# A change to a kernel

A Trainium2 kernel in Tile. Each change is traced through the code before it is run; then its result is given, and at the end why.

## The inputs

From the reference program:

~~~python
D_MODEL = 1024
BATCH = 1
SEQ = 1024
DEPTH = 2
GRID_W = 64
CTX_LEN = 256
N_ATT_HEADS = 4
ATT_HEAD_DIM = 64
ATT_V_DIM = 2 * ATT_HEAD_DIM
QK_WIDTH = N_ATT_HEADS * 2 * ATT_HEAD_DIM
ATT_WIDTH = N_ATT_HEADS * ATT_V_DIM
CONV_WIDTH = D_MODEL // 4
CONV_WIDTH_K = 3
FOURIER_WIDTH = D_MODEL // 4
FOURIER_GROUPS = 4
FOURIER_GROUP_DIM = FOURIER_WIDTH // FOURIER_GROUPS
MIX_WIDTH = ATT_WIDTH + CONV_WIDTH + FOURIER_WIDTH
IN_WIDTH = 2 * QK_WIDTH + ATT_WIDTH + 3 * CONV_WIDTH + FOURIER_WIDTH
SPLITS = (QK_WIDTH, 2 * QK_WIDTH, 2 * QK_WIDTH + ATT_WIDTH,
          2 * QK_WIDTH + ATT_WIDTH + CONV_WIDTH,
          2 * QK_WIDTH + ATT_WIDTH + 2 * CONV_WIDTH,
          2 * QK_WIDTH + ATT_WIDTH + 3 * CONV_WIDTH)
D_FF = 4 * D_MODEL
Q_BLOCK = 128
ROPE_BASE = 10000.0
LN_EPS = 1e-5
RMS_EPS = 1e-5
DEEPNORM_ALPHA = (2 * DEPTH) ** 0.25
DEEPNORM_BETA = (8 * DEPTH) ** -0.25
kernel_name = "hymba_diffattn_conv_fnet_deepnorm_trunk"
def setup_inputs(seed: int = 0) -> dict:
    key = jax.random.key(seed)
    ks = jax.random.split(key, 20)
    f32 = jnp.float32
    D = D_MODEL
    x = jax.random.normal(ks[0], (BATCH, SEQ, D), f32)
    c = jax.random.normal(ks[1], (BATCH, D), f32)
    ctx = jax.random.normal(ks[2], (BATCH, CTX_LEN, D), f32)
    c_ctx = jax.random.normal(ks[3], (D,), f32)
    w_mod = jax.random.normal(ks[4], (DEPTH, D, 6 * D), f32) * D ** -0.5
    b_mod = jax.random.normal(ks[5], (DEPTH, 6 * D), f32) * 0.02
    col_scale = jnp.ones((IN_WIDTH,), f32).at[2 * QK_WIDTH:2 * QK_WIDTH + ATT_WIDTH].set(DEEPNORM_BETA)
    w_in = jax.random.normal(ks[6], (DEPTH, D, IN_WIDTH), f32) * D ** -0.5 * col_scale
    diff_lambda = jax.random.normal(ks[7], (DEPTH, 4, ATT_HEAD_DIM), f32) * 0.1
    subln_w = 1.0 + 0.02 * jax.random.normal(ks[8], (DEPTH, ATT_V_DIM), f32)
    conv_w = jax.random.normal(ks[9], (DEPTH, CONV_WIDTH_K, CONV_WIDTH), f32) * CONV_WIDTH_K ** -0.5
    conv_b = jax.random.normal(ks[10], (DEPTH, CONV_WIDTH), f32) * 0.02
    w_out = jax.random.normal(ks[11], (DEPTH, MIX_WIDTH, D), f32) * MIX_WIDTH ** -0.5 * DEEPNORM_BETA
    ln1_g = 1.0 + 0.02 * jax.random.normal(ks[12], (DEPTH, D), f32)
    ln1_b = 0.02 * jax.random.normal(ks[13], (DEPTH, D), f32)
    w_up = jax.random.normal(ks[14], (DEPTH, D, D_FF), f32) * D ** -0.5 * DEEPNORM_BETA
    w_down = jax.random.normal(ks[15], (DEPTH, D_FF, D), f32) * D_FF ** -0.5 * DEEPNORM_BETA
    ln2_g = 1.0 + 0.02 * jax.random.normal(ks[16], (DEPTH, D), f32)
    ln2_b = 0.02 * jax.random.normal(ks[17], (DEPTH, D), f32)
    return {"x": x, "c": c, "ctx": ctx, "c_ctx": c_ctx, "w_mod": w_mod, "b_mod": b_mod,
            "w_in": w_in, "diff_lambda": diff_lambda, "subln_w": subln_w, "conv_w": conv_w,
            "conv_b": conv_b, "w_out": w_out, "ln1_g": ln1_g, "ln1_b": ln1_b, "w_up": w_up,
            "w_down": w_down, "ln2_g": ln2_g, "ln2_b": ln2_b}
def setup_inputs(seed=0):
    import zlib
    import numpy as np
    out = dict(_drawn_inputs(seed))
    spreads = {}
    factors = {'b_mod': 2.808, 'diff_lambda': 3.539, 'subln_w': 8.0, 'conv_b': 8.0}
    for name, (base, spread) in spreads.items():
        noise = np.random.default_rng([zlib.crc32(name.encode()), seed]).standard_normal(out[name].shape)
        drawn = base * np.exp(spread * noise) if base else spread * noise
        out[name] = __import__('jax').numpy.asarray(drawn.astype(out[name].dtype))
    for name, factor in factors.items():
        out[name] = (out[name] * factor).astype(out[name].dtype)
    return out
~~~

## The kernel

This version passes the check below. Parts that the changes do not touch are left out, as marked.

~~~python
import math
import numpy as np
import concourse.bacc as bacc
import concourse.bass as bass
import concourse.tile as tile
from concourse import mybir
from concourse.bass_utils import run_bass_kernel_spmd
F32 = mybir.dt.float32
F32R = mybir.dt.float32r
AF = mybir.ActivationFunctionType
ALU = mybir.AluOpType
AX = mybir.AxisListType
PSUM = bass.MemoryType.PSUM
DRAM = bass.MemoryType.DRAM
D = 1024
SEQ = 1024
CTX = 256
TOK = SEQ + CTX
DEPTH = 2
NH = 4
FF = 4096
KT = D // 128
NFF = FF // 128
ALPHA = (2 * DEPTH) ** 0.25
SCALE = 64 ** -0.5
LN_EPS = 1e-5
RMS_EPS = 1e-5
Q0, K0, U0, GB0, GC0, FB0 = 0, 4, 8, 10, 12, 14
REST = [(0, 2), (0, 3), (0, 4), (0, 5), (1, 0), (1, 1), (1, 2), (1, 3), (1, 4), (1, 5)]
NREST0 = 6
WQ = 2
BG = 4
SQ = 'scalar'
def host_layout(a):
    a = {k: np.asarray(v) for k, v in a.items()}
    xa = np.concatenate([a["x"][0], a["ctx"][0]], axis=0)
    o = {}
    o["xn"] = xa
    o["xT"] = xa.T.reshape(KT, 128, TOK)
    o["cT"] = np.stack([a["c"][0], a["c_ctx"]], 0).reshape(2, KT, 128).transpose(2, 1, 0)
    wm = a["w_mod"]
    o["wm01"] = wm[0][:, :2048].reshape(KT, 128, 2, KT, 128).transpose(3, 1, 0, 2, 4)
    o["wmr"] = np.stack([wm[l][:, c * D:(c + 1) * D].reshape(KT, 128, D).transpose(1, 0, 2)
                         for l, c in REST])
    o["bmc"] = a["b_mod"].reshape(2, 6, KT, 128).transpose(3, 0, 1, 2)
    o["bmr"] = a["b_mod"].reshape(2, 6, D)
    wi = a["w_in"]
    cols = [0, 128, 256, 384, 512, 640, 768, 896, 1536, 1664, 1792, 1920, 2048, 2176, 2304, 2432]
    o["wi"] = np.stack([np.stack([wi[l][:, c:c + 128].reshape(KT, 128, 128).transpose(1, 0, 2)
                                  for c in cols]) for l in range(2)])
    o["wv"] = wi[:, :, 1024:1536].reshape(2, KT, 128, 2, 256).transpose(0, 3, 2, 1, 4)
    o["wo"] = a["w_out"].reshape(2, KT, 128, D)
    o["wu"] = a["w_up"].reshape(2, KT, 128, NFF, 128).transpose(0, 3, 2, 1, 4)
    o["wd"] = a["w_down"].reshape(2, NFF, 128, D)
    cw = np.concatenate([a["conv_w"], a["conv_b"][:, None]], axis=1)
    o["cw"] = cw.reshape(2, 4, 2, 128).transpose(3, 0, 2, 1)
    ln = np.stack([a["ln1_g"], a["ln1_b"], a["ln2_g"], a["ln2_b"]], 1)
    o["lnr"] = ln
    o["lnc"] = ln.reshape(2, 4, KT, 128).transpose(3, 0, 1, 2)
    o["sub"] = a["subln_w"].T
    o["dl"] = a["diff_lambda"].reshape(1, 512)
    return {k: np.ascontiguousarray(v) for k, v in o.items()}
def const_arrays():
    o = {}
# ... lines 65 to 70 left out
    d = p % 64
    ang = (pos[d // 32] * inv[d % 16][:, None]).astype(np.float32).astype(np.float64)
    o["rc"] = np.cos(ang)
    o["rs"] = np.sin(ang) * np.where(d % 32 < 16, -1.0, 1.0)[:, None]
    i = np.arange(64)
    th = 2 * np.pi * ((i[:, None] * i[None]) % 64) / 64
    c = np.kron(np.eye(2), np.cos(th))
    s = np.kron(np.eye(2), np.sin(th))
    o["dm"] = np.stack([np.concatenate([c, -s], 1), np.concatenate([s, c], 1),
                        np.concatenate([-s, -c], 1)], 1)
    tr = (8 * np.arange(128)[None, :] + np.arange(8)[:, None]).reshape(-1)
    ph = 2 * np.pi * ((p[:, None] * tr[None]) % 1024) / 1024
    tc = (2 * np.arange(128)[None, :] + np.arange(2)[:, None]).reshape(-1)
    pc = 2 * np.pi * ((p[:, None] * tc[None]) % 256) / 256
    o["dc"] = np.concatenate([np.cos(ph) / 256, np.cos(pc) / 128], 1)
    o["ds"] = np.concatenate([np.sin(ph) / 256, np.sin(pc) / 128], 1)
    o["id"] = np.eye(128)
    o["f4"] = np.array([[1, 0], [0, 1], [1, 0], [0, 1]])
    return {k: np.ascontiguousarray(v.astype(np.float32)) for k, v in o.items()}
def chunks(n):
    out = []
    c = 0
    while c < n:
        out.append((c, min(512, n - c)))
        c += 512
    return out
class Prog:
    def __init__(self, nc, tc, a, out, pools):
        self.nc, self.tc, self.a, self.out = nc, tc, a, out
        self.cp, self.sp, self.pp, self.dp = pools
        self.n = 0
        self.wsrc, self.wrdy = [], []
        self.WQ = 2
        self.sq = getattr(nc, SQ)
        self.bg = []
    def nm(self, s):
        self.n += 1
        return f"{s}_{self.n}"
    def s5(self, dt=F32, shape=(128, 1280)):
        return self.sp.tile(list(shape), dt, tag="s5", bufs=self.N5, name=self.nm("a"))
    def s4(self, dt=F32, shape=(128, 1024)):
        return self.sp.tile(list(shape), dt, tag="s4", bufs=self.N4, name=self.nm("b"))
    def sm(self, shape, dt=F32, bufs=4, tag=None):
        tag = tag or "sm" + "x".join(map(str, shape))
        return self.cp.tile(list(shape), dt, tag=tag, bufs=bufs, name=self.nm("c"))
    def cst(self, shape, dt=F32):
        n = self.nm("k")
        return self.cp.tile(list(shape), dt, tag=n, bufs=1, name=n)
    def p3(self):
        t = self.pp.tile([128, 3, 512], F32, tag="p3", bufs=2, name=self.nm("p"))
        return t.rearrange("p a b -> p (a b)")
    def p1(self):
        return self.pp.tile([128, 512], F32, tag="p1", bufs=2, name=self.nm("q"))
    def dr(self, shape, dt=F32):
        n = self.nm("d")
        return self.dp.tile(list(shape), dt, tag=n, bufs=1, name=n)
    def load(self, dst, src):
        if dst.dtype == F32R:
            dst = dst.bitcast(F32)
        self.nc.sync.dma_start(dst, src)
    def store(self, dst, src):
        if src.dtype == F32R:
            src = src.bitcast(F32)
        self.sq.dma_start(dst, src)
    def lo(self, out, x, hi, eng=None):
        (eng or self.nc.vector).tensor_tensor(out, x, hi, op=ALU.subtract)
    def mm3(self, out, lh, ll, rh, rl, start, stop):
        mm = self.nc.tensor.matmul
        mm(out, lh, rh, start=start, stop=False)
        mm(out, lh, rl, start=False, stop=False)
        mm(out, ll, rh, start=False, stop=stop)
    def wq_push(self, src, shape, los=None):
        self.wsrc.append((src, shape, los))
    def wq_fill(self, depth):
        while self.wsrc and len(self.wrdy) < depth:
            src, shape, los = self.wsrc.pop(0)
            self.wrdy.append(self.wblock(src, shape, los=los))
    def wget(self):
        self.wq_fill(1)
        return self.wrdy.pop(0)
    def run_bg(self, n):
        while n > 0 and self.bg:
            try:
                n -= next(self.bg[0])
            except StopIteration:
                self.bg.pop(0)
    def flush_bg(self):
        while self.bg:
            self.run_bg(1)
# ... lines 160 to 211 left out
        ps = self.p1()
        for kt in range(KT):
# ... lines 214 to 218 left out
        pt = self.p1()
# ... lines 220 to 225 left out
    def mod_rest(self, idx):
# ... lines 227 to 231 left out
        for kt in range(KT):
            w = self.sp.tile([128, 1024], F32, tag="mw", bufs=2, name=self.nm("w"))
# ... lines 234 to 244 left out
        for v in vecs:
            hi = self.s4(F32R)
            lo = self.s4(F32R)
            nc.scalar.copy(hi, acc[v])
            self.lo(lo, acc[v], hi)
            yield 1
            if ch in (2, 5):
                row = self.s4(F32, [1, 1024])
                br = self.s4(F32, [1, 1024])
                self.load(br, self.a["bmr"][l, ch:ch + 1])
                for n in range(2):
                    ps = self.p1()
                    sl = slice(512 * n, 512 * n + 512)
                    nc.tensor.matmul(ps, self.ones, hi[:, sl], start=True, stop=False)
                    nc.tensor.matmul(ps, self.ones, lo[:, sl], start=False, stop=True)
                    nc.vector.tensor_tensor(row[:, sl], ps[0:1], br[:, sl], op=ALU.add)
                g = self.dr([1, 1024])
                self.store(g, row)
                self.grow[(l, ch, v)] = g
            else:
                ps = self.p1()
                for ct in range(KT):
                    sl = slice(128 * ct, 128 * ct + 128)
                    o = ps[:, 2 * ct:2 * ct + 2]
                    nc.tensor.matmul(o, hi[:, sl], self.ones[:, 0:2], start=True, stop=False)
                    nc.tensor.matmul(o, lo[:, sl], self.ones[:, 0:2], start=False, stop=True)
                pv = ps[:, 0:16].rearrange("p (k two) -> p k two", two=2)[:, :, 0]
                if ch in (1, 4):
                    nc.vector.scalar_tensor_tensor(self.modc[:, l, ch, v], pv, 1.0, self.bmc[:, l, ch],
                                                   op0=ALU.add, op1=ALU.add)
                else:
                    nc.vector.tensor_tensor(self.modc[:, l, ch, v], pv, self.bmc[:, l, ch], op=ALU.add)
            yield 0
    def fold(self, l, which, lc, ch, vecs):
        nc = self.nc
        A = self.cst([128, 2, KT])
        B = self.cst([128, 2, KT])
        for v in vecs:
            nc.vector.tensor_tensor(A[:, v], self.lnc[:, lc, which], self.modc[:, l, ch + 1, v], op=ALU.mult)
            nc.vector.tensor_tensor(B[:, v], self.lnc[:, lc, which + 1], self.modc[:, l, ch + 1, v], op=ALU.mult)
            nc.vector.tensor_tensor(B[:, v], B[:, v], self.modc[:, l, ch, v], op=ALU.add)
        return A, B
    def first_xmod(self):
        nc = self.nc
        X = []
        self.wq_push(self.a["wi"][0, FB0], [128, KT, 128])
        self.wq_push(self.a["wi"][0, FB0 + 1], [128, KT, 128])
        W, ps = [], []
        def part(kt):
            for b in range(2):
                for c, w in chunks(TOK):
                    self.mm3(ps[b][:, c:c + w], W[b][0][:, kt], W[b][1][:, kt], X[kt][0][:, c:c + w],
                             X[kt][1][:, c:c + w], kt == 0, kt == KT - 1)
        for kt in range(KT):
            x = self.s5()
            self.mod_first(kt)
            self.load(x, self.a["xT"][kt])
            for v, sl in ((0, slice(0, SEQ)), (1, slice(SEQ, TOK))):
                nc.vector.tensor_scalar(x[:, sl], x[:, sl], self.modc[:, 0, 1, v, kt:kt + 1],
                                        self.modc[:, 0, 0, v, kt:kt + 1], op0=ALU.mult, op1=ALU.add)
            hi = self.s5(F32R)
            lo = self.s5(F32R)
            nc.scalar.copy(hi, x)
            self.lo(lo, x, hi, nc.gpsimd)
            X.append((hi, lo))
            if kt == 1:
                W = [self.wget(), self.wget()]
# ... lines 312 to 314 left out
        part(KT - 1)
        return X, ps
    def wblock(self, src, shape, eng=None, los=None):
        raw = self.s4(F32, shape)
        self.load(raw, src)
        hi = self.s4(F32R, shape)
        lo = (los or self.s4)(F32R, shape)
        self.nc.scalar.copy(hi, raw)
        self.lo(lo, raw, hi, eng)
        return hi, lo
    def proj(self, X, n, bg=0):
        wh, wl = self.wget()
        self.wq_fill(self.WQ)
        ps = self.p3()
        for c, w in chunks(n):
            if bg:
                self.run_bg(1)
            for kt in range(KT):
                xh, xl = X[kt]
                self.mm3(ps[:, c:c + w], wh[:, kt], wl[:, kt], xh[:, c:c + w], xl[:, c:c + w],
                         kt == 0, kt == KT - 1)
        return ps
    def qk(self, ps, n, h, key):
        nc = self.nc
        x = self.s5()
        if key == "q":
            nc.scalar.mul(x[:, :n], ps[:, :n], SCALE)
        else:
            nc.scalar.copy(x[:, :n], ps[:, :n])
        sh = self.s4()
        nc.vector.stream_shuffle(sh, x[:, :SEQ], [i ^ 16 for i in range(32)])
# ... lines 346 to 349 left out
        lo = self.s5(F32R)
        nc.scalar.copy(hi[:, :n], x[:, :n])
        self.lo(lo[:, :n], x[:, :n], hi[:, :n])
        dh = self.dr([128, TOK])
        dl = self.dr([128, TOK])
        self.store(dh[:, :n], hi[:, :n])
        self.store(dl[:, :n], lo[:, :n])
        self.qkd[(key, h)] = (dh, dl)
    def vproj(self, X, l, pair):
        nc = self.nc
        w = [self.wget(), self.wget()]
        self.wq_fill(self.WQ)
        for t in range(TOK // 128):
            ps = self.p1()
            sl = slice(128 * t, 128 * t + 128)
            for kt in range(KT):
                xh, xl = X[kt]
                wh, wl = w[kt // 4]
                self.mm3(ps[:, :256], xh[:, sl], xl[:, sl], wh[:, kt % 4], wl[:, kt % 4],
                         kt == 0, kt == KT - 1)
            if t % 2 == 0:
                v = self.s4(F32R, [128, 2, 2, 256])
            nc.scalar.copy(v[:, 0, t % 2], ps[:, :256])
            self.lo(v[:, 1, t % 2], ps[:, :256], v[:, 0, t % 2])
            if t % 2:
                for i in range(2):
                    self.store(self.Vd[pair][i][:, t - 1:t + 1], v[:, i])
            yield
    def mt_store(self, kt, hi, lo, n):
        g, i = self.MTG[kt]
        self.store(self.MT[g][0][i, :, :n], hi[:, :n])
        self.store(self.MT[g][1][i, :, :n], lo[:, :n])
    def mix_out(self, x, kt, n):
        hi = self.s5(F32R)
        lo = self.s5(F32R)
        self.nc.scalar.copy(hi[:, :n], x[:, :n])
        self.lo(lo[:, :n], x[:, :n], hi[:, :n])
        self.mt_store(kt, hi, lo, n)
    def conv_u(self, X, n):
        z = self.s5()
        ps = self.proj(X, n)
        self.nc.scalar.copy(z[:, :n], ps[:, :n])
        return z
    def conv_gc(self, X, l, b, n, z):
        nc = self.nc
        ps = self.proj(X, n)
        nc.vector.tensor_tensor(z[:, :n], ps[:, :n], z[:, :n], op=ALU.mult)
        y = self.s5()
        c = self.cw[:, l, b]
        nc.vector.tensor_scalar(y[:, :n], z[:, :n], c[:, 1:2], c[:, 3:4], op0=ALU.mult, op1=ALU.add)
        for s, e in ((0, SEQ), (SEQ, n)):
            if e > s:
                nc.vector.scalar_tensor_tensor(y[:, s + 1:e], z[:, s:e - 1], c[:, 0:1], y[:, s + 1:e],
                                               op0=ALU.mult, op1=ALU.add)
                nc.vector.scalar_tensor_tensor(y[:, s:e - 1], z[:, s + 1:e], c[:, 2:3], y[:, s:e - 1],
                                               op0=ALU.mult, op1=ALU.add)
        return y
    def conv_gb(self, X, b, n, y):
        ps = self.proj(X, n)
        self.nc.vector.tensor_tensor(y[:, :n], ps[:, :n], y[:, :n], op=ALU.mult)
        self.mix_out(y, 4 + b, n)
    def fourier1(self, PS, n):
# ... lines 412 to 414 left out
        for b in range(2):
            f = self.s5()
            nc.scalar.copy(f[:, :n], PS[b][:, :n])
            eo = self.s4(F32, [128, 2, 4, 128])
            e, o = eo[:, 0], eo[:, 1]
            fv = f.rearrange("p (a q) -> p a q", q=128)
            R = self.s5(F32, [128, 10, 128])
# ... lines 422 to 441 left out
            lo = self.s5(F32R, [128, 10, 128])
            nc.scalar.copy(hi[:, :nr], R[:, :nr])
            self.lo(lo[:, :nr], R[:, :nr], hi[:, :nr])
            comps.append((hi, lo))
    def fourier2(self, n):
        nc = self.nc
        nr = n // 128
        comps = self.comps
        raw = self.s4(F32, [128, 3, 256])
        self.load(raw, self.a["dm"])
        dm = self.s4(F32R, [128, 3, 256]), self.s4(F32R, [128, 3, 256])
        nc.scalar.copy(dm[0], raw)
        self.lo(dm[1], raw, dm[0])
        cs = []
        for k in ("dc", "ds"):
            r = self.s5()
            self.load(r[:, :n], self.a[k][:, :n])
            h, lw = self.s5(F32R), self.s5(F32R)
            nc.scalar.copy(h[:, :n], r[:, :n])
            self.lo(lw[:, :n], r[:, :n], h[:, :n])
            cs.append((h, lw))
        terms = {0: [(0, 0)], 4: [(1, 0)],
                 1: [(2, 0), (5, 2)], 7: [(2, 0), (5, 1)],
# ... lines 465 to 467 left out
        for b in range(2):
            hi, lo = comps[b]
            po = self.p3()
            for r0 in range(0, nr, 2):
                ps = self.p1()
                for i in range(2):
                    tl = terms[r0 + i]
                    for j, (comp, m) in enumerate(tl):
                        self.mm3(ps[:, 256 * i:256 * i + 256], hi[:, comp], lo[:, comp],
                                 dm[0][:, m], dm[1][:, m], j == 0, j == len(tl) - 1)
                pm = self.s4(F32R, [128, 2, 512])
                nc.scalar.copy(pm[:, 0], ps)
                self.lo(pm[:, 1], ps, pm[:, 0])
                for i in range(2):
                    sl = slice(128 * (r0 + i), 128 * (r0 + i) + 128)
                    for j in range(2):
                        c = slice(256 * i + 128 * j, 256 * i + 128 * j + 128)
                        self.mm3(po[:, sl], pm[:, 0, c], pm[:, 1, c], cs[j][0][:, sl], cs[j][1][:, sl],
                                 j == 0, j == 1)
            h, lw = self.s5(F32R), self.s5(F32R)
            for s, e, nn in ((0, SEQ, 8), (SEQ, n, 2)):
                if e > s:
                    pv = po[:, s:e].rearrange("p (r s) -> p r s", r=nn)
                    hv = h[:, s:e].rearrange("p (s r) -> p r s", r=nn)
                    lv = lw[:, s:e].rearrange("p (s r) -> p r s", r=nn)
                    nc.scalar.copy(hv, pv)
                    self.lo(lv, pv, hv)
            self.mt_store(6 + b, h, lw, n)
    def in_proj(self, X, l, PS=None):
        n = TOK if l == 0 else SEQ
        self.WQ = WQ
        self.qkd = {}
        self.Vd = [[self.dr([128, 10, 256]) for _ in range(2)] for _ in range(2)]
        self.MTG = {4: (0, 0), 5: (0, 1), 6: (0, 2), 7: (0, 3), 0: (1, 0), 1: (1, 1), 2: (1, 2), 3: (2, 0)}
        self.MT = [[self.dr([c, 128, TOK]) for _ in range(2)] for c in (4, 3, 1)]
        wi = self.a["wi"][l]
        self.bg = [self.mod_rest(i) for i in (range(NREST0) if l == 0 else range(NREST0, len(REST)))]
        units = ["f0", "f1", "k0", "q0", "v0", "u0", "c0", "g0", "k1", "q1", "u1", "c1", "g1",
                 "k2", "q2", "k3", "q3", "v1"]
        base = {"f": FB0, "k": K0, "q": Q0, "u": U0, "c": GC0, "g": GB0}
        if PS is not None:
            units = units[2:]
        for u in units:
            b = int(u[1])
            if u[0] == "v":
                for i in range(2):
                    self.wq_push(self.a["wv"][l, b, :, 4 * i:4 * i + 4], [128, 4, 256])
            else:
                self.wq_push(wi[base[u[0]] + b], [128, KT, 128])
        self.wq_fill(2)
        if PS is None:
            PS = []
        else:
            self.fourier1(PS, n)
        st = {}
        for u in units:
            b = int(u[1])
            if u[0] == "f":
                PS.append(self.proj(X, n))
                if b:
                    self.fourier1(PS, n)
            elif u[0] in "kq":
                if u == "k0":
                    self.rc = self.s4()
                    self.load(self.rc, self.a["rc"])
                    self.rs = self.s4()
                    self.load(self.rs, self.a["rs"])
                m = TOK if u[0] == "k" else n
                self.qk(self.proj(X, m), m, b, u[0])
            elif u == "v0":
                for _ in self.vproj(X, l, 0):
                    pass
                self.fourier2(n)
            elif u[0] == "u":
                st["z"] = self.conv_u(X, n)
            elif u[0] == "c":
                st["y"] = self.conv_gc(X, l, b, n, st["z"])
            elif u[0] == "g":
                self.conv_gb(X, b, n, st["y"])
            self.run_bg(BG if u != "v0" else 2 * BG)
        self.flush_bg()
        self.v1 = self.vproj(X, l, 1)
    def v_load(self, h):
        V = []
        for i in range(2):
            v = self.s5(F32R, [128, 10, 128])
            self.load(v, self.Vd[h // 2][i][:, :, 128 * (h % 2):128 * (h % 2) + 128])
            V.append(v)
        return V
    def head_load(self, h, l):
        n = TOK if l == 0 else SEQ
        qh, ql = self.qkd[("q", h)]
        kh, kl = self.qkd[("k", h)]
        Q, K = [], []
        for p in range(2):
            r = slice(64 * p, 64 * p + 64)
            q = self.s5(F32R)
            self.load(q[0:64, :n], qh[r, :n])
            self.load(q[64:128, :n], ql[r, :n])
            k = self.s5(F32R), self.s5(F32R)
            for i in range(2):
                self.load(k[0][64 * i:64 * i + 64], kh[r])
                self.load(k[1][64 * i:64 * i + 64], kl[r])
            Q.append(q)
            K.append(k)
        return Q, K
    def att_S(self, l, h, qb, keys, p, E, S, sums):
        nc = self.nc
        Q, K = self.heads[h]
        nk = len(keys)
        k0 = 128 * keys[0]
        nkey = 128 * nk
        qs = slice(128 * qb, 128 * qb + 128)
        ps = self.p3()
        for c, w in chunks(nkey):
            ks = slice(k0 + c, k0 + c + w)
            nc.tensor.matmul(ps[:, c:c + w], Q[p][:, qs], K[p][0][:, ks], start=True, stop=False)
            nc.tensor.matmul(ps[:, c:c + w], Q[p][:, qs], K[p][1][:, ks], start=False, stop=True)
        mx = self.sm([128, 1], bufs=16)
        nc.vector.reduce_max(mx, ps[:, :nkey], axis=AX.X, negate=True)
        e = self.s5()
        s = sums[:, qb:qb + 1] if p == 0 else self.sm([128, 1], bufs=16)
        nc.scalar.activation(e[:, :nkey], ps[:, :nkey], AF.Exp, bias=mx, accum_out=s)
        E.append(e)
        S.append(s)
    def att_mix(self, l, nkey, E, S):
        nc = self.nc
        cf = self.sm([128, 1], bufs=16)
        nc.vector.reciprocal(cf, S[1])
        nc.vector.scalar_tensor_tensor(cf, cf, self.nlam[:, l:l + 1], S[0], op0=ALU.mult, op1=ALU.mult)
        nc.gpsimd.tensor_scalar(E[1][:, :nkey], E[1][:, :nkey], cf, 0.0, op0=ALU.mult, op1=ALU.add)
        nc.gpsimd.tensor_tensor(E[0][:, :nkey], E[1][:, :nkey], E[0][:, :nkey], op=ALU.add)
    def att_T(self, nk, E, aT, b):
        nc = self.nc
        for g in range((nk + 3) // 4):
            w = min(4, nk - 4 * g)
            pt = self.p1().rearrange("p (a q) -> p a q", q=128)
            for i in range(w):
                c = 128 * (4 * g + i)
                nc.tensor.transpose(pt[:, i], E[0][:, c:c + 128], self.ident)
            ah, al = aT[g]
            bs = slice(128 * b, 128 * b + 128)
            nc.scalar.copy(ah[:, :w, bs], pt[:, :w])
            self.lo(al[:, :w, bs], pt[:, :w], ah[:, :w, bs])
    def att_AV(self, l, h, qb, keys, aT, oT, sums, m):
        nc = self.nc
        V = self.vh[h]
        nk = len(keys)
        po = self.p1()[:, :256]
        for i, kt in enumerate(keys):
            ah, al = aT[i // 4]
            self.mm3(po, V[0][:, kt], V[1][:, kt], ah[:, i % 4], al[:, i % 4], i == 0, i == nk - 1)
        o = oT[:, 128 * qb:128 * qb + 256]
        nc.scalar.copy(o, po)
        sq = self.s4(F32, [128, 256])
        nc.scalar.activation(sq, po, AF.Square)
        ms = m[:, qb:qb + 2]
        nc.vector.scalar_tensor_tensor(ms, sums[:, qb:qb + 2], RMS_EPS, sums[:, qb:qb + 2],
                                       op0=ALU.mult, op1=ALU.mult)
        yield
        ps = self.p1()
        for t in range(2):
            c = slice(128 * t, 128 * t + 128)
            nc.tensor.matmul(ps[:, 2 * t:2 * t + 2], sq[:, c], self.one, start=True, stop=True)
        pv = ps[:, 0:4].rearrange("p (t two) -> p t two", two=2)[:, :, 0]
        nc.vector.scalar_tensor_tensor(ms, pv, 1.0 / 128, ms, op0=ALU.mult, op1=ALU.add)
        if h == NH - 1:
            nc.gpsimd.tensor_tensor(ms, ms, self.mhalf[:, 0:2], op=ALU.pow)
    def att_fin(self, l, h, oT, m):
        nc = self.nc
        n = TOK if l == 0 else SEQ
        nb = n // 128
        nc.gpsimd.tensor_tensor(m[:, :nb], m[:, :nb], self.mhalf[:, :nb], op=ALU.pow)
        yield
        pt = self.p1()
        nc.tensor.transpose(pt[0:nb, 0:128], m[:, :nb], self.ident)
        mr = self.sm([10, 128], bufs=2)
        nc.vector.tensor_copy(mr[0:nb], pt[0:nb, 0:128])
        dm = self.dr([10, 128])
        self.store(dm[0:nb], mr[0:nb])
        mb = self.s5()
        self.load(mb[:, :n], dm.rearrange("a b -> (a b)")[None, :n].to_broadcast([128, n]))
        nc.vector.scalar_tensor_tensor(oT[:, :n], oT[:, :n], self.sub[:, l:l + 1], mb[:, :n],
                                       op0=ALU.mult, op1=ALU.mult)
        self.mix_out(oT, h, n)
    def att_last(self, l, oT, m):
        nc = self.nc
        n = TOK if l == 0 else SEQ
        hi, lo = self.last
        for c, w in chunks(n):
            pt = self.p1()
            for i in range(w // 128):
                t = c // 128 + i
                nc.tensor.transpose(pt[:, 128 * i:128 * i + 128], m[:, t:t + 1].to_broadcast([128, 128]),
                                    self.ident)
            cs = slice(c, c + w)
            nc.vector.scalar_tensor_tensor(oT[:, cs], oT[:, cs], self.sub[:, l:l + 1], pt[:, :w],
                                           op0=ALU.mult, op1=ALU.mult)
            nc.scalar.copy(hi[:, cs], oT[:, cs])
            self.lo(lo[:, cs], oT[:, cs], hi[:, cs])
            yield
    def attention(self, l):
        jobs = []
        for h in range(NH):
            groups = [(2 * j, range(0, 10)) for j in range(4)]
            if l == 0:
                groups.insert(3, (8, range(8, 10)))
            for gi, (qb, keys) in enumerate(groups):
                for b in range(2):
                    jobs.append((h, qb, keys, b, gi == 0 and b == 0, gi == len(groups) - 1 and b == 1))
        st = {}
        tails = []
        for kt in range(KT):
            self.wq_push(self.a["wo"][l, kt], [128, D], self.s5)
        self.heads = {0: self.head_load(0, l)}
        self.vh = {}
        def run_tails():
            for f in list(tails):
                try:
                    next(f)
                except StopIteration:
                    tails.remove(f)
        def v1(k):
            for _ in range(k):
                try:
                    next(self.v1)
                except StopIteration:
                    pass
        N = len(jobs)
        for i in range(N + 3):
            if i < N:
                h, qb, keys, b, first, last = jobs[i]
                if first:
                    st["h", h] = (self.s5(), self.sm([128, 10], bufs=3, tag="sums"),
                                  self.sm([128, 10], bufs=3, tag="mrow"))
                st[i] = E, S = [], []
                self.att_S(l, h, qb + b, keys, 0, E, S, st["h", h][1])
            if i < 2:
                v1(5)
                if i == 1:
                    v1(1)
                    self.vh[0] = self.v_load(0)
            if 0 < i <= N:
                self.att_mix(l, 128 * len(jobs[i - 1][2]), *st[i - 1])
            if i < N:
                self.att_S(l, h, qb + b, keys, 1, E, S, st["h", h][1])
                if qb == 2 and b == 1 and h + 1 < NH:
                    self.heads[h + 1] = self.head_load(h + 1, l)
                    self.vh[h + 1] = self.v_load(h + 1)
                if h == NH - 1 and qb == 4:
                    self.wq_fill(4 if b == 0 else 8)
            run_tails()
            k = i - 2
            if 0 <= k < N:
                h, qb, keys, b, first, last = jobs[k]
                nk = len(keys)
                if b == 0:
                    st["aT", h, qb] = [(self.s4(F32R, [128, 4, 256]), self.s4(F32R, [128, 4, 256]))
                                       for _ in range((nk + 3) // 4)]
                self.att_T(nk, st.pop(k)[0], st["aT", h, qb], b)
            k = i - 3
            if 0 <= k < N:
                h, qb, keys, b, first, last = jobs[k]
                if b == 1:
                    tails.append(self.att_AV(l, h, qb, keys, st.pop(("aT", h, qb)), *st["h", h]))
                    next(tails[-1])
                if h and qb == 0 and b == 1:
                    tails.append(self.att_fin(l, h - 1, st["h", h - 1][0], st["h", h - 1][2]))
                    next(tails[-1])
        self.wq_fill(8)
        self.tails = tails
        oT, _, m = st["h", NH - 1]
        self.last = self.s5(F32R), self.s5(F32R)
        self.fin = self.att_last(l, oT, m)
    def layernorm(self, y):
        nc = self.nc
        st = self.sm([128, 2, 6], bufs=3)
        for i in range(2):
            nc.vector.bn_stats(st[:, i], y[:, 512 * i:512 * i + 512])
        mv = self.sm([128, 2], bufs=4, tag="mv")
        nc.vector.bn_aggr(mv, st)
        r = self.sm([128, 1], bufs=16)
        nc.vector.tensor_scalar(r, mv[:, 1:2], LN_EPS, None, op0=ALU.add)
        nc.gpsimd.tensor_tensor(r, r, self.mhalf[:, 0:1], op=ALU.pow)
        nc.vector.tensor_scalar(y, y, mv[:, 0:1], r, op0=ALU.subtract, op1=ALU.mult)
    def bcast(self, ap):
        t = self.s4()
        self.load(t, ap.to_broadcast([128, D]))
        return t
    def to_T(self, ys, A, B, v, X, t0):
        nc = self.nc
        w = 128 * len(ys)
        for kp in range(KT // 2):
            pt = self.p1()
            tmp = self.s4(F32, [128, 512])
            for k in range(2):
                kt = 2 * kp + k
                for i, y in enumerate(ys):
                    nc.tensor.transpose(pt[:, w * k + 128 * i:w * k + 128 * i + 128],
                                        y[:, 128 * kt:128 * kt + 128], self.ident)
            for k in range(2):
                kt = 2 * kp + k
                hi, lo = X[kt]
                sl = slice(t0, t0 + w)
                pk = pt[:, w * k:w * k + w]
                tk = tmp[:, w * k:w * k + w]
                nc.scalar.activation(hi[:, sl], pk, AF.Identity, bias=B[:, v, kt:kt + 1],
                                     scale=A[:, v, kt:kt + 1])
                if k:
                    nc.vector.tensor_scalar(tk, pk, A[:, v, kt:kt + 1], B[:, v, kt:kt + 1],
                                            op0=ALU.mult, op1=ALU.add)
                else:
                    nc.scalar.activation(tk, pk, AF.Identity, bias=B[:, v, kt:kt + 1],
                                         scale=A[:, v, kt:kt + 1])
                self.lo(lo[:, sl], tk, hi[:, sl], nc.gpsimd)
            yield
    def out_proj(self, l):
        nc = self.nc
        n = TOK if l == 0 else SEQ
        T = n // 128
        W = [self.wget() for kt in range(KT)]
        A, B = self.fold(l, 0, l, 3, (0, 1) if l == 0 else (0,))
# ... lines 790 to 796 left out
        def step(k=1):
            for _ in range(k):
                if work:
                    try:
                        next(work[0])
                    except StopIteration:
                        work.pop(0)
                        step()
        def mload(t):
            sl = slice(128 * t, 128 * t + 128)
            ld[t] = (self.s4(F32R, [128, KT, 128]), self.s4(F32R, [128, KT, 128]), self.p3())
            for g, k0, k1 in ((0, 4, 8), (1, 0, 3)):
                for i in range(2):
                    self.load(ld[t][i][:, k0:k1], self.MT[g][i][:, :, sl].rearrange("k p t -> p k t"))
        order = (4, 5, 6, 7, 0, 1, 2, 3)
        def mms(t, c, part=3):
            mh, ml, ps = ld[t]
            sl = slice(128 * t, 128 * t + 128)
            for i, kt in enumerate(order):
                if (i < 7 and part & 1) or (i == 7 and part & 2):
                    lh, ll = (mh[:, kt], ml[:, kt]) if i < 7 else (self.last[0][:, sl], self.last[1][:, sl])
                    self.mm3(ps[:, c:c + 512], lh, ll, W[kt][0][:, c:c + 512],
                             W[kt][1][:, c:c + 512], i == 0, i == KT - 1)
        def post(t):
            ps = ld.pop(t)[2]
            v = int(t >= 8)
            if v not in gs:
                gs[v] = self.bcast(self.grow[(l, 2, v)])
            xr = self.s4()
            self.load(xr, self.xres[t])
            y = self.s4()
            nc.vector.tensor_tensor(y, ps[:, :D], gs[v], op=ALU.mult)
# ... lines 829 to 831 left out
            nc.gpsimd.tensor_tensor(xr, xr, lb, op=ALU.add)
            d = self.dr([128, D])
            self.store(d, xr)
            self.X2d[t] = d
            return y
        ys = {}
        mload(0)
        mload(1)
        mms(0, 0, 1)
        for f in self.tails:
            for _ in f:
                pass
        mms(0, 512, 1)
        next(self.fin)
        mms(1, 0, 1)
        for _ in self.fin:
            pass
        mms(1, 512, 1)
        for t in range(T):
            if t >= 2:
                mload(t)
            for c in (0, 512):
                mms(t, c, 2 if t < 2 else 3)
                step()
            ys[t] = post(t)
            if t == 1:
                X2 += [(self.s5(F32R), self.s5(F32R)) for _ in range(KT)]
            if t % 2 == 0 and t >= 2:
                work.append(self.to_T([ys.pop(t - 2), ys.pop(t - 1)], A, B, int(t - 2 >= 8), X2, 128 * (t - 2)))
        work.append(self.to_T([ys.pop(T - 2), ys.pop(T - 1)], A, B, int(T - 2 >= 8), X2, 128 * (T - 2)))
# ... lines 862 to 864 left out
    def up(self, X2, l, f, n):
        nc = self.nc
        ps = self.proj(X2, n)
        r = self.s5()
        nc.scalar.activation(r[:, :n], ps[:, :n], AF.Relu)
        hi, lo = self.s5(F32R), self.s5(F32R)
        nc.scalar.activation(hi[:, :n], r[:, :n], AF.Square)
        nc.gpsimd.tensor_tensor(r[:, :n], r[:, :n], r[:, :n], op=ALU.mult)
        self.lo(lo[:, :n], r[:, :n], hi[:, :n])
        return hi, lo
    def down(self, l, j, H, n, post=None, W=None, step=None):
        nc = self.nc
        if W is None:
            W = {0: [self.wget() for i in range(2)]}
# ... lines 879 to 899 left out
    def mlp(self, X2, l):
# ... lines 901 to 904 left out
        H = {}
        seq = [("u", 0), ("u", 1), ("u", 2)]
        J = NFF // 2
# ... lines 908 to 918 left out
        def fold_res(t):
            v = int(t >= 8)
            if v not in self.gs:
                self.gs[v] = self.bcast(self.grow[(l, 5, v)])
            xr = self.s4()
            self.load(xr, self.X2d[t])
            y = self.acc[t]
            nc.gpsimd.tensor_tensor(y, y, self.gs[v], op=ALU.mult)
            nc.vector.scalar_tensor_tensor(y, xr, ALPHA, y, op0=ALU.mult, op1=ALU.add)
# ... lines 928 to 933 left out
    def finish(self, l):
        nc = self.nc
        n = TOK if l == 0 else SEQ
        T = n // 128
        last = l == DEPTH - 1
        W = {}
# ... lines 940 to 952 left out
        X = []
        if not last:
            A, B = self.fold(l + 1, 2, l, 0, (0, 1))
# ... lines 956 to 958 left out
        def step(k=1):
            for _ in range(k):
                if work:
                    try:
                        next(work[0])
                    except StopIteration:
                        work.pop(0)
                        step()
        def resid(t, eng):
            y = ys[t]
            v = int(t >= 8)
            if last or v == 0:
# ... lines 971 to 975 left out
                else:
                    d = self.dr([128, D])
                    self.store(d, xr)
                    xres[t] = d
        def pair(t):
            if not X:
                X.extend((self.s5(F32R), self.s5(F32R)) for _ in range(KT))
            yield from self.to_T([ys[t], ys[t + 1]], A, B, int(t >= 8), X, 128 * t)
            for i in range(2):
                resid(t + i, nc.gpsimd)
                ys.pop(t + i)
            yield
        def post(t):
            y = self.acc[t]
            self.layernorm(y)
            ys[t] = y
            if last:
                resid(t, nc.vector if t == T - 1 else nc.gpsimd)
            elif t % 2:
                work.append(pair(t - 1))
# ... lines 996 to 1000 left out
def build(nc, a, out, upto=99):
    Prog.N5, Prog.N4 = 25, 20
    with tile.TileContext(nc, schedule_with_timeline_sim=True) as tc:
        with tc.tile_pool(name="cp", bufs=1) as cp, tc.tile_pool(name="sp", bufs=1) as sp, \
             tc.tile_pool(name="pp", bufs=1, space=PSUM) as pp, \
             tc.tile_pool(name="dp", bufs=1, space=DRAM) as dp:
            P = Prog(nc, tc, a, out, (cp, sp, pp, dp))
# ... lines 1008 to 1010 left out
            X, PS = P.first_xmod()
            step = 0
            for l in range(DEPTH):
                for f in (lambda: P.in_proj(X, l, PS if l == 0 else None), lambda: P.attention(l), lambda: P.out_proj(l),
# ... lines 1015 to 1020 left out
                    if step % 5 == 4:
                        X = r
                    step += 1
    return P
def kernel(**inputs):
    arr = host_layout(inputs)
    arr.update(const_arrays())
    nc = bacc.Bacc("TRN2", target_bir_lowering=False, num_devices=1, dynamic_dma_scratch_size=1024)
    a = {k: nc.dram_tensor(k, list(v.shape), F32, kind="ExternalInput").ap() for k, v in arr.items()}
    out = nc.dram_tensor("out", [SEQ, D], F32, kind="ExternalOutput").ap()
    build(nc, a, out)
    r = run_bass_kernel_spmd(nc, [arr], core_ids=[0])
    return np.asarray(r.results[0]["out"]).reshape(1, SEQ, D)
~~~

## The check

Each version is built for the chip and then run in the instruction-level simulator with its race detector on. The run must end, and the outputs must be finite and agree with the reference within bounds. A version can fail by a data race, a semaphore race, a deadlock, NaN or inf, wrong values, a read of memory that it has not written, or a refusal by the build. The simulator fills memory that was never written with NaN and refuses most reads of bytes that still belong to an earlier tile. Tile gives a tile its slot at its first write; tiles of one tag take their slots in the order in which the code first writes them, while other ready work may be reordered; a deadlock over slots is found when the kernel is built.

## Change 1, to the kernel above

~~~diff
--- before.py
+++ after.py
@@ -30,6 +30,8 @@
 NREST0 = 6
 WQ = 2
 BG = 4
+SLICES = (2, 4, 7)
+LAG = 2
 SQ = 'scalar'
 def host_layout(a):
     a = {k: np.asarray(v) for k, v in a.items()}
@@ -368,12 +370,12 @@
                 self.mm3(ps[:, :256], xh[:, sl], xl[:, sl], wh[:, kt % 4], wl[:, kt % 4],
                          kt == 0, kt == KT - 1)
             if t % 2 == 0:
-                v = self.s4(F32R, [128, 2, 2, 256])
-            nc.scalar.copy(v[:, 0, t % 2], ps[:, :256])
-            self.lo(v[:, 1, t % 2], ps[:, :256], v[:, 0, t % 2])
+                v = self.s4(F32, [128, 2, 256])
             if t % 2:
-                for i in range(2):
-                    self.store(self.Vd[pair][i][:, t - 1:t + 1], v[:, i])
+                nc.vector.tensor_copy(v[:, 1], ps[:, :256])
+                self.store(self.Vd[pair][:, t - 1:t + 1], v)
+            else:
+                nc.scalar.copy(v[:, 0], ps[:, :256])
             yield
     def mt_store(self, kt, hi, lo, n):
         g, i = self.MTG[kt]
@@ -497,7 +499,7 @@
         n = TOK if l == 0 else SEQ
         self.WQ = WQ
         self.qkd = {}
-        self.Vd = [[self.dr([128, 10, 256]) for _ in range(2)] for _ in range(2)]
+        self.Vd = [self.dr([128, 10, 256]) for _ in range(2)]
         self.MTG = {4: (0, 0), 5: (0, 1), 6: (0, 2), 7: (0, 3), 0: (1, 0), 1: (1, 1), 2: (1, 2), 3: (2, 0)}
         self.MT = [[self.dr([c, 128, TOK]) for _ in range(2)] for c in (4, 3, 1)]
         wi = self.a["wi"][l]
@@ -548,12 +550,9 @@
         self.flush_bg()
         self.v1 = self.vproj(X, l, 1)
     def v_load(self, h):
-        V = []
-        for i in range(2):
-            v = self.s5(F32R, [128, 10, 128])
-            self.load(v, self.Vd[h // 2][i][:, :, 128 * (h % 2):128 * (h % 2) + 128])
-            V.append(v)
-        return V
+        v = self.s5(F32, [128, 10, 128])
+        self.load(v, self.Vd[h // 2][:, :, 128 * (h % 2):128 * (h % 2) + 128])
+        return v
     def head_load(self, h, l):
         n = TOK if l == 0 else SEQ
         qh, ql = self.qkd[("q", h)]
@@ -605,18 +604,21 @@
             for i in range(w):
                 c = 128 * (4 * g + i)
                 nc.tensor.transpose(pt[:, i], E[0][:, c:c + 128], self.ident)
-            ah, al = aT[g]
             bs = slice(128 * b, 128 * b + 128)
-            nc.scalar.copy(ah[:, :w, bs], pt[:, :w])
-            self.lo(al[:, :w, bs], pt[:, :w], ah[:, :w, bs])
+            if g == 1:
+                nc.vector.tensor_copy(aT[g][:, :w, bs], pt[:, :w])
+            else:
+                nc.scalar.copy(aT[g][:, :w, bs], pt[:, :w])
+            yield
     def att_AV(self, l, h, qb, keys, aT, oT, sums, m):
         nc = self.nc
         V = self.vh[h]
         nk = len(keys)
         po = self.p1()[:, :256]
         for i, kt in enumerate(keys):
-            ah, al = aT[i // 4]
-            self.mm3(po, V[0][:, kt], V[1][:, kt], ah[:, i % 4], al[:, i % 4], i == 0, i == nk - 1)
+            nc.tensor.matmul(po, V[:, kt], aT[i // 4][:, i % 4], start=i == 0, stop=i == nk - 1)
+            if i in SLICES and i < nk - 1:
+                yield
         o = oT[:, 128 * qb:128 * qb + 256]
         nc.scalar.copy(o, po)
         sq = self.s4(F32, [128, 256])
@@ -694,7 +696,15 @@
                 except StopIteration:
                     pass
         N = len(jobs)
-        for i in range(N + 3):
+        none = iter(())
+        avq = []
+        def av():
+            if avq:
+                try:
+                    next(avq[0])
+                except StopIteration:
+                    avq.pop(0)
+        for i in range(N + LAG + 1):
             if i < N:
                 h, qb, keys, b, first, last = jobs[i]
                 if first:
@@ -707,6 +717,7 @@
                 if i == 1:
                     v1(1)
                     self.vh[0] = self.v_load(0)
+            av()
             if 0 < i <= N:
                 self.att_mix(l, 128 * len(jobs[i - 1][2]), *st[i - 1])
             if i < N:
@@ -715,25 +726,31 @@
                     self.heads[h + 1] = self.head_load(h + 1, l)
                     self.vh[h + 1] = self.v_load(h + 1)
                 if h == NH - 1 and qb == 4:
-                    self.wq_fill(4 if b == 0 else 8)
-            run_tails()
-            k = i - 2
+                    self.wq_fill(2 + 2 * b)
+            k = i - LAG
+            T = none
             if 0 <= k < N:
                 h, qb, keys, b, first, last = jobs[k]
                 nk = len(keys)
                 if b == 0:
-                    st["aT", h, qb] = [(self.s4(F32R, [128, 4, 256]), self.s4(F32R, [128, 4, 256]))
-                                       for _ in range((nk + 3) // 4)]
-                self.att_T(nk, st.pop(k)[0], st["aT", h, qb], b)
-            k = i - 3
-            if 0 <= k < N:
-                h, qb, keys, b, first, last = jobs[k]
-                if b == 1:
-                    tails.append(self.att_AV(l, h, qb, keys, st.pop(("aT", h, qb)), *st["h", h]))
-                    next(tails[-1])
-                if h and qb == 0 and b == 1:
-                    tails.append(self.att_fin(l, h - 1, st["h", h - 1][0], st["h", h - 1][2]))
-                    next(tails[-1])
+                    st["aT", h, qb] = [self.s4(F32, [128, 4, 256]) for _ in range((nk + 3) // 4)]
+                T = self.att_T(nk, st.pop(k)[0], st["aT", h, qb], b)
+            next(T, None)
+            av()
+            for _ in T:
+                pass
+            run_tails()
+            if 0 <= k < N and b == 1:
+                def whole(l=l, h=h, qb=qb, keys=keys, fin=(h and qb == 0)):
+                    g = self.att_AV(l, h, qb, keys, st.pop(("aT", h, qb)), *st["h", h])
+                    yield from g
+                    if fin:
+                        f = self.att_fin(l, h - 1, st["h", h - 1][0], st["h", h - 1][2])
+                        next(f)
+                        tails.append(f)
+                avq.append(whole())
+        while avq:
+            av()
         self.wq_fill(8)
         self.tails = tails
         oT, _, m = st["h", NH - 1]
~~~

### Trace

1. Hunks in order.
 - Constants `SLICES = (2, 4, 7)` and `LAG = 2` are added.
 - `vproj`: the `v` tile becomes F32 [128,2,256] (tag s4). ScalarE copies even t, VectorE copies odd t, and one store goes to `Vd[pair]`.
 - `in_proj`: `Vd` becomes one DRAM tile per pair.
 - `v_load`: one F32 s5 tile instead of two.
 - `att_T`: one F32 aT tile per group, and it becomes a generator that yields per group.
 - `att_AV`: plain F32 matmuls, with yields inside the accumulation of `po` (tag p1).
 - `attention`: queue `avq`, helper `av()` called twice per iteration, `wq_fill(2 + 2 * b)`, generator `whole()` that also starts `att_fin`, and a drain `while avq: av()` after the loop.

2. `vproj` operands. `ps[:, :256]` goes into `v[:, 0]` or `v[:, 1]`, each [128,256]. The store at odd t sends [128,2,256] to `Vd[pair][:, t-1:t+1]`, the same shape. TOK//128 = 10 is even, so t = 0,1 up to 8,9 all pair up. `v_load` reads [128,10,128] after all ten trips, because `v1(5)` at i=0 and `v1(5)`, `v1(1)` at i=1 precede `self.vh[0] = self.v_load(0)`. Both engines may read PSUM. This closes.

3. `att_AV` operands. `V[:, kt]` is [128,128] F32 and `aT[i // 4][:, i % 4]` is [128,256] F32. Dtypes match, and the output is 256 fp32 columns in one bank. Keys 8 and 9 in layer 0 give nk=2, and `aT` then has one tile. `g == 1` copies on VectorE into slots 0..3. All elements the matmuls read are written by the two `b` halves, and `whole` is appended only after b=1. These are sound.

4. Could `po`, held open across yields, starve tag p1 (bufs=2)? The queue advances only its head, so one `po` is open at a time. Between slices the other p1 tiles (`pt` of `att_T`, `pt` of `att_fin`, `ps` of `vproj`) are each written and read within one step. The second-phase `ps` comes after `po` has been copied and squared. At most two are live in code order, so executing in code order always fits. The bank of `po` belongs to `po` alone, so another tile's `start=True` clears bits in a different bank.

5. Work rate of `avq`. For nk=10, one `whole` takes next-calls ending after i=2, i=4, i=7, then after `ms`, then the finish with StopIteration: 5 calls. For nk=2 there is no slice yield: 2 calls. Each iteration gives two calls, and a pair arrives every two iterations, so supply is 4 per pair against demand 5. A backlog grows.

6. Does the backlog overrun s4 (20 slots)? In layer 1, pair j is allocated at i=2j+2 and appended at the end of i=2j+3. The first useful call is at i=4. At i=30, before its first `av`, 52 calls are done. Its two calls bring pair 10 to call 4, leaving its `aT` free once calls 53 and 54 have read it. Even counting one tile of pair 10, pairs 11 to 13 hold 9 and pair 14 holds 3, making 13. Four `wo` hi tiles (after `wq_fill(4)` at i=29) and one `sq` give 18. That fits under 20, so no slot deadlock in s4.

7. s5 (25 slots) at i=19 in layer 1: Q/K of two heads 12, V of heads 1 to 3 is 3, E 4, one oT, two `wo` lo tiles, about 22. The transient `mb`, `hi`, `lo` of `att_fin` do not fall there (head 0's fin comes at i=16, head 1's at i=26). No overrun appears. The `sums` and `mrow` tags with bufs=3 hold too: head 0 finishes well before head 3's first write.

8. Closure names in `whole`: `l, h, qb, keys, fin` are bound as defaults. `st.pop(("aT", h, qb))` and `st["h", h]` are looked up at first next with those bound values, and those entries exist. FIFO order puts every `ms` of head h-1 before `att_fin(h-1)` runs its pow. The last head's oT and `m` are complete after the drain, before `att_last`.

9. When does `att_fin` for head 2 run, relative to the readers of its stores? It is started by the pair with h=3, qb=0.
 - Layer 0: pairs per head cost 5,5,5,2,5 = 22 calls. Head 3's first pair ends at call 66+5 = 71. Starting at i=4, call 71 is the first `av` of i=39. `run_tails()` in that same iteration completes `att_fin`, and the loop runs to i=42. Fine here.
 - Layer 1: N=32, and the loop covers i=0..34. Useful calls are i=4..34, 31×2 = 62. The queue never empties, since demand exceeds supply. Head 3's first pair is pair 12, which ends at call 13×5 = 65. That is past 62, so it finishes in `while avq: av()`.

10. In that drain, `whole` does `f = self.att_fin(...)`, `next(f)`, `tails.append(f)`. The `next` issues only the pow. The drain has no `run_tails()`. So the transpose, the broadcast, the scaling and `self.mix_out(oT, h, n)` of head 2 stay pending in `self.tails`.

11. Who reads head 2's rows? `MTG` maps 2 to (1, 2), so `mix_out` writes `self.MT[1][0][2]` and `self.MT[1][1][2]`. `out_proj` has `mload(0)`, `mload(1)`, `mms(0, 0, 1)`, and only then `for f in self.tails:`. `mload` takes `(1, 0, 3)`: it loads all three entries of `self.MT[1][i][:, :, sl]`, entry 2 included. So for tokens 0..255 of layer 1 the load is traced before the store that fills those bytes.

12. Can something order it correctly after all? Tile derives dependencies from code order, so the later store is made to wait for the load, not the reverse. Could earlier bytes stand there? `in_proj` makes `MT` anew per layer through `dr`, with a fresh tag and name, so layer 0's values are not in this tile. Entries 0 and 1 are stored by heads 0 and 1 in the loop (head 1's fin at call 45, i=26). Entry 2 has never been written. The old code started head 2's `att_fin` directly in the loop at k=i-3 and `run_tails` finished it an iteration later, leaving only the last AV tail for `out_proj`; that guarantee is gone. The left-out part of `out_proj` before `step` is not seen, but the printed run of tails follows `mload(1)`.

13. Weighing: operands, PSUM use, slots and closures hold. The certain fault, on every schedule, is the layer 1 load of `MT[1][·][2]` ahead of its only writer. The memory is DRAM that was never written, so the simulator would hold NaN there. The read of unwritten memory is met first, with a NaN report as the second possibility. The forecast is a failure by reading memory not yet written.

Verdict before the run: it reads memory that it has not written, or goes out of bounds (chance of passing: 4 in 100).

### Result

The version produced NaN or inf.

~~~text
NonfiniteError: d_2000_12482 has 16384 nan elements, 33.33333333333333%
~~~

## Trying a fix

Steps 9 to 12 found this. The 16384 NaN elements are 128 × 128, one third of a 3 × 128 × 128 load: entry 2 of `MT[1]`. The drain must finish head 2's `att_fin` before `out_proj` traces `mload(0)`, so `run_tails()` belongs there.

~~~diff
--- before.py
+++ after.py
@@ -752,4 +752,5 @@
         while avq:
             av()
+            run_tails()
         self.wq_fill(8)
         self.tails = tails
~~~

Call 65, the third of the drain, appends head 2's `att_fin`; `run_tails()` then traces its `mix_out` stores before `mload(0)`. No `po` is open there, so `pt` fits in p1. In s5, `mb`, `hi` and `lo` join at most 6 Q/K, 1 V, 2 oT and 4 `wo` tiles, 16 of 25. Layer 0 ran its `att_fin` inside the loop. A later hidden fault remains possible, but a pass is likely. Chance of passing: 90 in 100.

The patched version passed the check.

The run confirms that the one added `run_tails()` suffices under the check; the patched version was not run on a chip. It cures the fault and keeps the whole change. "The drain must finish" is too strong: emptying `self.tails` ahead of `mload(0)` in `out_proj` would give the same order, though no run tested that.

## Why change 1 failed

Tile takes dependencies from code order, so a load traced before the only store to its bytes is never made to wait for it. Before the change, in layer 1, head 2's `att_fin` started inside the loop at i=28 and `run_tails` finished it at i=29, with no queue ahead of it.

A chip would be harmed too (not run): no earlier line writes those DRAM bytes, so stale data would feed `mms`.

The trace in hindsight. The failure and its cause were forecast correctly, but not the report. Steps 9 to 11 decide it.

One sentence of step 13 is false: "The read of unwritten memory is met first, with a NaN report as the second possibility". The report was of non-finite values, as the NaN fill stated for the simulator implies.

The result of step 2 stands, but its reason does not fit `self.vh[0]`: `v1` fills `Vd[1]`, while that load reads `Vd[0]`, which unit `v0` had filled in `in_proj`.

Both builds finished, which settles the slot doubts of steps 4, 6 and 7 for the failing version and for the patched version. Step 12 notes that part of `out_proj` is left out; the printed order was enough.

To carry over. When work moves into a queue served a fixed number of calls per iteration, count calls per item against calls supplied, and check that every write still pending when the loop ends is traced before its first reader in code order.
